# A change to a kernel

A Trainium2 kernel in Tile. Each change is traced through the code before it is run; then its result is given, and at the end why.

## The inputs

From the reference program:

~~~python
D_MODEL = 1024
BATCH = 1
SEQ = 1024
DEPTH = 2
DEC_BATCH = 1
DEC_SEQ = 64
PAST_LEN = 512
CHUNK = 64
N_EVEN = DEPTH - DEPTH // 2
N_ODD = DEPTH // 2
A_HEADS = 8
A_HEAD_DIM = D_MODEL // 16
A_WIDTH = A_HEADS * A_HEAD_DIM
A_BLOCK = 128
POOL_WINDOWS = (2, 4, 8, 16)
B_GROUPS = len(POOL_WINDOWS)
B_GROUP_DIM = D_MODEL // 8
B_WIDTH = B_GROUPS * B_GROUP_DIM
POOL_HIST = max(POOL_WINDOWS) - 1
C_WIDTH = D_MODEL // 2
C_KERNEL = 31
D_WIDTH = D_MODEL // 2
D_KERNEL = 3
EVEN_IN = 2 * A_WIDTH + B_WIDTH
ODD_IN = 2 * C_WIDTH + 3 * D_WIDTH
MIX_WIDTH = A_WIDTH + B_WIDTH
D_FF = 4 * D_MODEL
EPS = 1e-6
kernel_name = "hybrid_chunkmlp_pool_conformer_shortconv_step"
_drawn_inputs = setup_inputs
def setup_inputs(seed: int = 0) -> dict:
    key = jax.random.key(seed)
    ks = jax.random.split(key, 32)
    f32 = jnp.float32
    def nrm(k, shape, scale):
        return jax.random.normal(k, shape, f32) * scale
    return {
        "x_prompt": nrm(ks[0], (BATCH, SEQ, D_MODEL), 1.0),
        "x_sample": nrm(ks[1], (DEC_BATCH, DEC_SEQ, D_MODEL), 1.0),
        "state_pool": nrm(ks[2], (N_EVEN, DEC_BATCH, POOL_HIST, B_WIDTH), 1.0),
        "state_conv_c": nrm(ks[3], (N_ODD, DEC_BATCH, C_KERNEL - 1, C_WIDTH), 0.5),
        "state_conv_d": nrm(ks[4], (N_ODD, DEC_BATCH, D_KERNEL - 1, D_WIDTH), 1.0),
        "norm_mix_g": 1.0 + nrm(ks[5], (DEPTH, D_MODEL), 0.05),
        "norm_ffn_g": 1.0 + nrm(ks[6], (DEPTH, D_MODEL), 0.05),
        "final_norm_g": 1.0 + nrm(ks[7], (D_MODEL,), 0.05),
        "w_in_even": nrm(ks[8], (N_EVEN, D_MODEL, EVEN_IN), D_MODEL ** -0.5),
        "w_out_even": nrm(ks[9], (N_EVEN, MIX_WIDTH, D_MODEL), 0.5 * MIX_WIDTH ** -0.5),
        "a_w_s": nrm(ks[10], (N_EVEN, A_HEADS, A_BLOCK, A_BLOCK), A_BLOCK ** -0.5),
        "a_b_s": 1.0 + nrm(ks[11], (N_EVEN, A_HEADS, A_BLOCK), 0.05),
        "a_ln_g": 1.0 + nrm(ks[12], (N_EVEN, A_WIDTH), 0.05),
        "a_ln_b": nrm(ks[13], (N_EVEN, A_WIDTH), 0.02),
        "b_pool_w": nrm(ks[14], (N_EVEN, B_GROUPS, B_GROUP_DIM, B_GROUP_DIM), B_GROUP_DIM ** -0.5),
        "b_scale": 1.0 + nrm(ks[15], (N_EVEN, B_WIDTH), 0.1),
        "w_in_odd": nrm(ks[16], (N_ODD, D_MODEL, ODD_IN), D_MODEL ** -0.5),
        "w_out_odd": nrm(ks[17], (N_ODD, MIX_WIDTH, D_MODEL), 0.5 * MIX_WIDTH ** -0.5),
        "c_conv_w": nrm(ks[18], (N_ODD, C_KERNEL, C_WIDTH), C_KERNEL ** -0.5),
        "c_conv_b": nrm(ks[19], (N_ODD, C_WIDTH), 0.02),
        "c_ln_g": 1.0 + nrm(ks[20], (N_ODD, C_WIDTH), 0.05),
        "c_ln_b": nrm(ks[21], (N_ODD, C_WIDTH), 0.02),
        "d_conv_w": nrm(ks[22], (N_ODD, D_KERNEL, D_WIDTH), D_KERNEL ** -0.5),
        "w_ff1": nrm(ks[23], (DEPTH, D_MODEL, D_FF), D_MODEL ** -0.5),
        "w_ff2": nrm(ks[24], (DEPTH, D_FF, D_MODEL), 0.5 * D_FF ** -0.5),
    }
def setup_inputs(seed=0):
    import zlib
    import numpy as np
    out = dict(_drawn_inputs(seed))
    spreads = {}
    factors = {'a_b_s': 3.449, 'a_ln_b': 2.872, 'c_conv_b': 8.0, 'c_ln_g': 5.707, 'c_ln_b': 24.053}
    for name, (base, spread) in spreads.items():
        noise = np.random.default_rng([zlib.crc32(name.encode()), seed]).standard_normal(out[name].shape)
        drawn = base * np.exp(spread * noise) if base else spread * noise
        out[name] = __import__('jax').numpy.asarray(drawn.astype(out[name].dtype))
    for name, factor in factors.items():
        out[name] = (out[name] * factor).astype(out[name].dtype)
    return out
~~~

## The kernel

This version passes the check below. Parts that the changes do not touch are left out, as marked.

~~~python
from contextlib import ExitStack, nullcontext
import numpy as np
import concourse.bacc as bacc
import concourse.bass as bass
import concourse.tile as tile
from concourse import mybir
from concourse._compat import with_exitstack
from concourse.bass_utils import run_bass_kernel_spmd
F32 = mybir.dt.float32
F32R = mybir.dt.float32r
AF = mybir.ActivationFunctionType
ALU = mybir.AluOpType
P = 128
D = 1024
SEQ = 1024
DEC = 64
T = SEQ + DEC
KT = D // P
DFF = 4096
EPS = 1e-6
CH = [(0, 364), (364, 726), (726, 1088)]
NQ = 272
NH = 2 * NQ
C4 = [(NQ * i, NQ * i + NQ) for i in range(4)]
CW = 512
HB, HC, HD = 15, 30, 2
O_G = 0
O_BS = O_G + 5 * KT
O_CB = O_BS + 4
O_LG = O_CB + 4
O_LB = O_LG + 4
O_CW = O_LB + 4
O_DW = O_CW + 4 * 31
O_COR = O_DW + 4 * 3
NPAR = O_COR + 4 * 16
def segs(a, b, halo):
    out = []
    if a < SEQ:
        e = min(b, SEQ)
        out.append((0, halo + a, e - a))
    if b > SEQ:
        s = max(a, SEQ)
        out.append((s - a, 2 * halo + s, b - s))
    return out
@with_exitstack
def encoder(ctx, tc, ins, outs):
    nc = tc.nc
    act, dve, gp, pe, dma = nc.scalar, nc.vector, nc.gpsimd, nc.tensor, nc.sync
    pool = ctx.enter_context(tc.tile_pool(name="sb", bufs=1))
    uid = [0]
    stage, opened = {}, {}
    def open_side(side):
        close_side(side)
        uid[0] += 1
        es = ExitStack()
        p = es.enter_context(tc.tile_pool(name=f"{side}{uid[0]}", bufs=1, side=side, reuse_waits="tile"))
        opened[side] = es, p
    def close_side(side):
        if side in opened:
            opened.pop(side)[0].close()
    def open_psum(name, pairs):
        if stage:
            stage["exit"].close()
        es = stage["exit"] = ExitStack()
        stage["pairs"] = pairs
        stage["ps"] = es.enter_context(
            tc.tile_pool(name=f"ps{name}", bufs=1, space=bass.MemoryType.PSUM, reuse_waits="tile")
        )
    RIGHT = {"P1", "P2", "t", "raw", "FA", "vr", "sq", "RAW", "e", "cin", "dd", "wide", "yt"}
    LEFT = {"Q1", "Q2", "FB", "vl", "h", "cc"}
    def sb(shape, dt, tag, bufs):
        uid[0] += 1
        p = opened["right"][1] if tag in RIGHT else opened["left"][1] if tag in LEFT else pool
        return p.tile(shape, dt, tag=tag, bufs=bufs, name=f"{tag}_{uid[0]}")
    def p1():
        return sb([P, T], F32R, "P1", 8)
    def p2():
        return sb([P, T], F32R, "P2", 8)
    def q1(dt=F32R, n=T):
        return sb([P, n], dt, "Q1", 8)
    def q2(dt=F32R, n=T):
        return sb([P, n], dt, "Q2", 8)
    def tmp():
        return sb([P, 392], F32, "t", 7)
    def vr(n=NH):
        return sb([P, n], F32, "vr", 4)
    def vl(n=NH):
        return sb([P, n], F32, "vl", 4)
    turn = [0]
    def vs():
        turn[0] += 1
        return vl() if turn[0] % 2 else vr()
    def square_tile(n=NH):
        return sb([P, n], F32, "sq", 1)
    def raw_tile(n):
        if state["form"]:
            return sb([P, n], F32, "RAW", 2)
        return sb([P, n], F32, "raw", 2)
    def xs(n=T, dt=F32):
        return sb([P, n], dt, "X", 8)
    def psum():
        uid[0] += 1
        return stage["ps"].tile([P, 512], F32, tag="ps", bufs=5, name=f"ps_{uid[0]}")
    def psum3():
        uid[0] += 1
        return stage["ps"].tile([P, 1536], F32, tag="ps3", bufs=1, name=f"ps3_{uid[0]}")
    def pair():
        uid[0] += 1
        return stage["ps"].tile([P, 2, 512], F32, tag="pp", bufs=stage["pairs"], name=f"pp_{uid[0]}")
# ... lines 110 to 120 left out
    def col(o):
        return par[:, o : o + 1]
    def split(hi, lo, src):
        act.activation(hi, src, AF.Copy)
        dve.tensor_tensor(lo, src, hi.bitcast(F32), ALU.subtract)
    queue = []
    state = {"made": 0, "form": False}
    begun = set()
    made = {}
    SLOTS = 6
    def wslot(name, shape):
        uid[0] += 1
        return pool.tile(shape, F32R, tag="W", bufs=SLOTS, name=f"{name}_{uid[0]}")
    def plan(key, src, kind):
        queue.append((key, src, kind))
    def unit(src):
        raw = raw_tile(1024)
        wd = src.shape[1]
        dma.dma_start(out=raw[:, :wd], in_=src)
        if wd == 512:
            w = wslot("W", [P, 2, 512])
            hi, lo = w[:, 0], w[:, 1]
        else:
            hi, lo = wslot("Wh", [P, 1024]), wslot("Wl", [P, 1024])
        split(hi[:, :wd], lo[:, :wd], raw[:, :wd])
        return hi, lo
    four = {}
    def form(key, src):
        f = key[-1]
        kind, get = src
        if f == 0:
            raw, e = raw_tile(2048), sb([P, 512], F32, "e", 1)
            n = get(raw)
            if kind == "f1":
                blk = [raw[:, 512 * i : 512 * i + 512] for i in range(4)]
                four["as"] = lambda t: t
                four["e"] = e
            else:
                r = raw.rearrange("p (k b c) -> p k b c", k=4, b=4)
                blk = [r[:, :n, i, :] for i in range(4)]
                four["as"] = lambda t, n=n: t[:, : n * P].rearrange("p (k c) -> p k c", k=n)
                four["e"] = four["as"](e)
            four["blk"], four["n"] = blk, n
        a11, a12, a21, a22 = four["blk"]
        e = four["e"]
        if f == 1:
            gp.tensor_tensor(e, a21, a22, ALU.add)
            gp.tensor_tensor(a21, a11, a21, ALU.subtract)
        if f == 2:
            gp.tensor_tensor(a11, e, a11, ALU.subtract)
        if f == 5:
            gp.tensor_tensor(a12, a12, a11, ALU.subtract)
        w = wslot("W", [P, 2, 512])
        split(four["as"](w[:, 0]), four["as"](w[:, 1]), (a11, e, a11, a12, a21, a12, a22)[f])
        return w
    def slots(src, kind):
        return 2 if kind == "w" and src.shape[1] == 1024 else 1
    def ahead(n):
        while state["made"] < len(queue):
            key, src, kind = queue[state["made"]]
            if kind == "stage":
                if key not in begun:
                    return
                state["made"] += 1
                continue
            if sum(s for s, _ in made.values()) + slots(src, kind) > n:
                return
            state["made"] += 1
            made[key] = (slots(src, kind), unit(src) if kind == "w" else form(key, src))
    def take(key, depth=4):
        while key not in made:
            n = len(made)
            ahead(sum(s for s, _ in made.values()) + 2)
            assert len(made) > n, key
        got = made.pop(key)[1]
        ahead(depth)
        return got
    def mm3(ps, pairs, first=True, last=True):
        n = len(pairs)
        for i, (lh, ll, rh, rl) in enumerate(pairs):
            s, e = first and i == 0, last and i == n - 1
            pe.matmul(ps, ll, rh, start=s, stop=False)
            pe.matmul(ps, lh, rl, start=False, stop=False)
            pe.matmul(ps, lh, rh, start=False, stop=e)
    def unit_pairs(w, h, c, ks, chunks=CH):
        a, b = chunks[c]
        return [
            (w[0][:, k * P : (k + 1) * P], w[1][:, k * P : (k + 1) * P], h[0][k][:, a:b], h[1][k][:, a:b])
            for k in ks
        ]
    def width(c):
        return CH[c][1] - CH[c][0]
    acc = sb([P, T], F32, "acc", 1)
    def add_square(at, x, first, eng=dve):
        n = x.shape[1]
        if first:
            act.activation(at, x, AF.Square)
        else:
            sq = tmp()
            act.activation(sq[:, :n], x, AF.Square)
            eng.tensor_tensor(at, at, sq[:, :n], ALU.add)
    def rsqrt_of(ps, n, r):
        a = tmp()
        act.activation(r, ps[:, :n], AF.Abs_reciprocal_sqrt, bias=epst)
        dve.scalar_tensor_tensor(out=a[:, :n], in0=ps[:, :n], scalar=EPS, in1=r, op0=ALU.add, op1=ALU.mult)
        dve.scalar_tensor_tensor(out=a[:, :n], in0=a[:, :n], scalar=-0.5, in1=r, op0=ALU.mult, op1=ALU.mult)
        dve.scalar_tensor_tensor(out=r, in0=a[:, :n], scalar=1.5, in1=r, op0=ALU.add, op1=ALU.mult)
        return r
    def rms(a, b):
        ps = psum()
        pe.matmul(ps[:, : b - a], ones, acc[:, a:b], start=True, stop=True)
        return rsqrt_of(ps, b - a, acc[:, a:b])
    def gain(h, k, x, gi, a, b):
        g = col(O_G + gi * KT + k)
        hi, lo = h[0][k][:, a:b], h[1][k][:, a:b]
        act.activation(hi, x, AF.Copy, scale=g)
        dve.scalar_tensor_tensor(out=lo, in0=x, scalar=g, in1=hi.bitcast(F32), op0=ALU.mult, op1=ALU.subtract)
    def rms_half(c, t):
        ps = pair()
        a = c * NH
        r = acc[:, a : a + NH].rearrange("p (h t) -> p h t", h=2)
        for i in range(2):
            pe.matmul(ps[:, i, :NQ], ones, r[:, i], start=True, stop=True)
        ps, t = ps[:, :, :NQ], halves(t)
        act.activation(r, ps, AF.Abs_reciprocal_sqrt, bias=epst)
        dve.scalar_tensor_tensor(out=t, in0=ps, scalar=EPS, in1=r, op0=ALU.add, op1=ALU.mult)
        dve.scalar_tensor_tensor(out=t, in0=t, scalar=-0.5, in1=r, op0=ALU.mult, op1=ALU.mult)
        dve.scalar_tensor_tensor(out=r, in0=t, scalar=1.5, in1=r, op0=ALU.add, op1=ALU.mult)
        return acc[:, a : a + NH]
    def halves(t):
        return t.rearrange("p (h t) -> p h t", h=2)
    for g in (3, 2, 1, 0):
        plan(("b", g), ins["wb"][g], "w")
    for m in range(4):
        plan(("u", m), ins["wu"][m], "w")
    MS = [m for k in range(4) for m in (k, k + 4)]
    for m in MS:
        plan(("o0", m), ins["wo0"][m], "w")
    for m in MS:
        plan(("o0b", m), ins["wo0"][m][:, 512:], "w")
    for m in MS:
        plan(("o0a", m), ins["wo0"][m][:, :512], "w")
    STEPS1 = [(0, (0,)), (1, (0,)), (0, (1,)), (1, (1,))] + [(i, (0, 1)) for i in range(2, 16)]
    STEPS2 = [(2, 0, 2, (2,)), (3, 0, 3, (3,)), (1, 0, 1, ()), (0, 0, 4, (4,))]
    STEPS2 += [((w - 4) % 4, w - 4, w, (w,)) for w in range(5, 16)]
    STEPS2 = [(*s, (0, 1)) for s in STEPS2]
    STEPS2 += [(j, 12 + j, 16, (), (c,)) for c in (1, 0) for j in range(4)]
    def plan_ff(layer):
        plan(f"f{layer}", None, "stage")
        for s, (i, _) in enumerate(STEPS1):
            def get1(raw, i=i):
                dma.dma_start(out=raw, in_=ins[f"wf1_{layer}"][i])
                return 4
            for f in range(7):
                plan(("f1", layer, s, f), ("f1", get1), "form")
        for s, (j, a, b, _, _) in enumerate(STEPS2):
            def get2(raw, j=j, a=a, b=b):
                r = raw[:, : (b - a) * 512].rearrange("p (k e) -> p k e", e=512)
                dma.dma_start(out=r, in_=ins[f"wf2_{layer}"][j, a:b].rearrange("k p e -> p k e"))
                return b - a
            for f in range(7):
                plan(("f2", layer, s, f), ("f2", get2), "form")
    plan_ff(0)
    plan("m1", None, "stage")
    for j in range(4):
        plan(("cg", j), ins["wi1"][4 + j], "w")
        plan(("ca", j), ins["wi1"][j], "w")
    for j in range(4):
        plan(("dc", j), ins["wi1"][12 + j], "w")
        plan(("dx", j), ins["wi1"][16 + j], "w")
        plan(("db", j), ins["wi1"][8 + j], "w")
    for m in MS:
        plan(("o1d", m), ins["wo1d"][m], "w")
    for c in range(2):
        for m in MS:
            plan(("o1c", c, m), ins["wo1c"][m], "w")
    plan_ff(1)
    open_psum("m0", 0)
# ... lines 299 to 301 left out
    def load_piece(a, b, tiles, per):
        x0 = []
        for k0 in range(0, KT, per):
            n = min(per, KT - k0)
            t = tiles()[:, : n * (b - a)].rearrange("p (k t) -> p k t", k=n)
            dma.dma_start(out=t, in_=ins["xT"][k0 : k0 + n, :, a:b].rearrange("k p t -> p k t"))
            x0.append(t)
        return x0
    def gains(x0, a, b):
        for k, xk in enumerate(t[:, k] for t in x0 for k in range(t.shape[1])):
            gain(h, k, xk, 0, a, b)
    def squares(x0, a, b, eng=gp):
        for t in x0:
            act.activation(t, t, AF.Square)
        s = [t[:, k] for t in x0 for k in range(t.shape[1])]
        eng.tensor_tensor(acc[:, a:b], s[0], s[1], ALU.add)
        for xk in s[2:]:
            eng.tensor_tensor(acc[:, a:b], acc[:, a:b], xk, ALU.add)
    PIECES = [(0, 128), (128, 256), (256, 384), (384, 736), (736, T)]
    dma.dma_start(out=par, in_=ins["par"])
    wv, wvr = [], []
    for i in range(4):
        wvr.append(xs(1024))
        dma.dma_start(out=wvr[i], in_=ins["wv"][i])
        if i == 0:
            x0 = [load_piece(*PIECES[0], lambda: xs(1024), KT)]
    x0.append(load_piece(*PIECES[1], lambda: xs(1024), KT))
    x0.append(load_piece(*PIECES[2], lambda: xs(1024), KT))
    lnab = xs(1024)
    dma.dma_start(out=lnab, in_=ins["lnab"])
    x0.append(load_piece(*PIECES[3], lambda: q1(F32), 3))
    for i in range(4):
        wv.append((q2(n=1024), q2(n=1024)))
        split(*wv[i], wvr[i])
        if i == 0:
            gains(x0[0], *PIECES[0])
    squares(x0[0], *PIECES[0])
    vt = []
    vps = [None] * 9
    def v_product(t):
        ps = vps[t] = psum()
        o = min(t * P, T - P)
        pick = lambda hk: hk[:, o : o + P]
        mm3(
            ps,
# ... lines 347 to 355 left out
        )
    vrt = [None] * 9
    def v_ms(t):
        o = min(t * P, T - P)
        ms = psum()
        pe.matmul(ms[:, :1], acc[:, o : o + P], ones[:, :1], start=True, stop=True)
        rt = vrt[t] = sb([P, 1], F32, "rt", 4)
        dve.tensor_scalar(out=rt, in0=ms[:, :1], scalar1=EPS, scalar2=1.0, op0=ALU.add, op1=ALU.mult)
        gp.tensor_tensor(rt, rt, half, ALU.pow)
    def v_norms(t):
        ps, rt = vps[t], vrt[t]
        g = sb([P, 512], F32, "raw", 2)
        act.activation(g, ps, AF.Gelu_apprx_tanh, scale=rt)
        st = sb([P, 6], F32, "st", 2)
        dve.bn_stats(st, g)
        mv = sb([P, 2], F32, "mv", 2)
        dve.bn_aggr(mv, st)
        rs = sb([P, 1], F32, "rs", 2)
        gp.tensor_scalar(out=rs, in0=mv[:, 1:2], scalar1=EPS, scalar2=1.0, op0=ALU.add, op1=ALU.mult)
        gp.tensor_tensor(rs, rs, half, ALU.pow)
        dve.scalar_tensor_tensor(
            out=g, in0=g, scalar=mv[:, 0:1], in1=lnab[:, :512], op0=ALU.subtract, op1=ALU.mult
        )
        dve.scalar_tensor_tensor(out=g, in0=g, scalar=rs, in1=lnab[:, 512:], op0=ALU.mult, op1=ALU.add)
        if t == 8:
            dma.dma_start(out=outs["v_s"], in_=g[P - DEC :, :])
        vv = q1(F32R, 1024)
        split(vv[:, :512], vv[:, 512:], g)
        vt.append(vv)
    def gating(blks):
        j = DEC if blks[0] == 8 else P
        p3 = psum3()
        for hp in range(4):
            ps = p3[:, 512 * hp : 512 * hp + 512] if hp < 3 else psum()
            p4 = ps.rearrange("p (b h i) -> p b h i", b=2, h=2)
            for bi, blk in enumerate(blks):
                vh = vt[blk][P - j :, hp * P : (hp + 1) * P]
                vl = vt[blk][P - j :, 512 + hp * P : 512 + (hp + 1) * P]
                wh, wl = (w[:, 2 * hp : 2 * hp + 2, :] for w in ((wsh3, wsl3) if j == P else wss3))
                mm3(p4[:, bi, :, :j], [(vh, vl, wh, wl)])
            nb = len(blks)
            o = blks[0] * P
            for q in range(2):
                r = slice(64 * q, 64 * q + 64)
                dve.tensor_tensor(
                    mix[hp][r, o : o + nb * j].rearrange("p (b i) -> p b i", b=nb),
                    p4[r, :nb, q, :j],
                    bsb[r, hp * P : hp * P + j].unsqueeze(1).to_broadcast([64, nb, j]),
                    ALU.add,
                )
    v_product(0)
# ... lines 407 to 421 left out
    dma.dma_start(out=bsb, in_=ins["bsb"])
    wsh, wsl = xs(1024, F32R), xs(1024, F32R)
    wsr = sb([P, 8, P], F32, "raw", 2)
    dma.dma_start(out=wsr, in_=ins["wsT"])
# ... lines 426 to 443 left out
    wsr = sb([P, 8, DEC], F32, "raw", 2)
    dma.dma_start(out=wsr[P - DEC :], in_=ins["wsT"][:DEC, :, :DEC])
# ... lines 446 to 462 left out
    pwr = sb([P, 512], F32, "raw", 2)
    dma.dma_start(out=pwr, in_=ins["pw"])
    split(pw[:, :512], pw[:, 512:], pwr)
    NE = 2 * HB + T
# ... lines 467 to 470 left out
        dma.dma_start(out=z[:, HB + SEQ : 2 * HB + SEQ], in_=ins["spT"][g])
# ... lines 472 to 480 left out
        dma.dma_start(out=outs["pool_p"][g], in_=z[:, SEQ : SEQ + HB])
        dma.dma_start(out=outs["pool_s"][g], in_=z[:, NE - HB :])
# ... lines 483 to 499 left out
    def pool_out(g, pp):
        yb[g] = (q2(), q2())
        for c, (a, b) in enumerate(CH):
            ps = psum()
            n = b - a
            wsl_ = slice(g * P, (g + 1) * P)
            mm3(ps[:, :n], [(pw[:, wsl_], pw[:, 512 + g * P : 512 + (g + 1) * P], pp[0][:, a:b], pp[1][:, a:b])])
            hi, lo = yb[g][0][:, a:b], yb[g][1][:, a:b]
            act.activation(hi, ps[:, :n], AF.Copy, scale=col(O_BS + g))
            dve.scalar_tensor_tensor(
                out=lo, in0=ps[:, :n], scalar=col(O_BS + g), in1=hi.bitcast(F32), op0=ALU.mult, op1=ALU.subtract
            )
    parts = [None] * 4
    for g in (3, 2, 1, 0):
        parts[g] = pool_in(g)
        if g < 3:
            between.append(lambda g=g: pool_out(g + 1, parts[g + 1]))
    between.append(lambda: pool_out(0, parts[0]))
    ya = []
    def u_tile(m):
        w = take(("u", m))
        ya.append((q1(), q1()))
        for c, (a, b) in enumerate(CH):
            ps = psum()
            n = b - a
            mm3(ps[:, :n], unit_pairs(w, h, c, range(KT)))
            if between and c == 0:
                between.pop(0)()
            u = tmp()
            dve.tensor_tensor(u[:, :n], ps[:, :n], acc[:, a:b], ALU.mult)
            act.activation(u[:, :n], u[:, :n], AF.Gelu_apprx_tanh)
            dve.tensor_tensor(mix[m][:, a:b], mix[m][:, a:b], u[:, :n], ALU.mult)
            split(ya[m][0][:, a:b], ya[m][1][:, a:b], mix[m][:, a:b])
    for m in range(4):
        u_tile(m)
    x = []
    def load_x(src):
        x.clear()
        for m in range(KT):
            xm = xs()
            dma.dma_start(out=xm, in_=src[m])
            x.append(xm)
    beside = []
    def aside(n=1):
        for _ in range(n):
            if beside:
                beside.pop(0)()
    PLACE = [0, 1, 2, 3, 5, 4, 6]
    FF = {}
    def open_first():
        open_side("right")
        state["form"] = True
        for k in range(4):
            FF[0, k] = sb([P, 7, 2, NQ], F32R, "FA", 4)
    def open_second():
        open_side("left")
        vl()
        for k in (3, 2, 0, 1):
            FF[1, k] = sb([P, 7, 2, NQ], F32R, "FB", 4)
    def forms_of_x(layer, k, c):
        a = c * NH
        g = lambda k: col(O_G + (2 * layer + 1) * KT + k)
        b = []
        def put(f, n, src):
            t = FF[c, k][:, f : f + n]
            split(t[:, :, 0], t[:, :, 1], src)
        def gains_():
            for i in range(2):
                b.append(halves(vr()))
                act.activation(b[i], halves(x[k + 4 * i][:, a : a + NH]), AF.Copy, scale=g(k + 4 * i))
            b.extend([halves(vr()), halves(vr())])
        def first():
            y1, y2, u, w = b
            gp.tensor_tensor(u[:, 0], y1[:, 1], y1[:, 0], ALU.subtract)
            gp.tensor_tensor(w[:, 0], y2[:, 1], y1[:, 1], ALU.subtract)
            put(0, 1, y1[:, 0:1])
        def second():
            y1, y2, u, w = b
            gp.tensor_tensor(u[:, 1], y2[:, 1], u[:, 0], ALU.subtract)
            put(3, 2, y2)
        def third():
            y1, y2, u, w = b
            gp.tensor_tensor(w[:, 1], y2[:, 0], u[:, 1], ALU.subtract)
            put(1, 2, u)
        return [gains_, first, second, third, lambda: put(5, 2, b[3])]
    def add_out(m, c, w, t, ks):
        a = c * NH
        ps = pair()
        for i in range(2):
            o = a + i * NQ
            mm3(
                ps[:, i, :NQ],
                [
                    (
                        w[0][:, q * P : (q + 1) * P],
                        w[1][:, q * P : (q + 1) * P],
                        t[0][k][:, o : o + NQ],
                        t[1][k][:, o : o + NQ],
                    )
                    for q, k in ks
                ],
            )
        xm = halves(x[m][:, a : a + NH])
        dve.tensor_tensor(xm, xm, ps[:, :, :NQ], ALU.add)
    def add_squares(m, c):
        a = c * NH
        at, xm = acc[:, a : a + NH], x[m][:, a : a + NH]
        if m == 0:
            act.activation(at, xm, AF.Square)
        else:
            sq = square_tile()
            act.activation(sq, xm, AF.Square)
            gp.tensor_tensor(at, at, sq, ALU.add)
    def last_parts(layer, c, weights, t, ks):
        later = []
        for m in MS:
            add_out(m, c, weights(m), t, ks)
            aside(2)
            add_squares(m, c)
            aside(1)
            if m >= 4:
                (beside if c == 0 else later).extend(forms_of_x(layer, m - 4, c))
        aside(len(beside))
        beside.extend(later)
    load_x(ins["xT"])
    open_psum("f0", 4)
    open_first()
    begun.add("f0")
    mixed = [t[0] for t in ya + yb], [t[1] for t in ya + yb]
    last_parts(0, 0, lambda m: take(("o0", m)), mixed, [(k, k) for k in (4, 5, 6, 7, 0, 1, 2, 3)])
    for i, m in enumerate(MS):
        add_out(m, 1, take(("o0b", m), 5), mixed, [(k - 4, k) for k in range(4, 8)])
        if i == 1:
            rms_half(0, vr())
    last_parts(0, 1, lambda m: take(("o0a", m), 5), mixed, [(k, k) for k in range(4)])
    drp = ctx.enter_context(tc.tile_pool(name="dr", bufs=1, space=bass.MemoryType.DRAM))
    xd = [drp.tile([P, T], F32, tag=f"xd{m}", name=f"xd{m}") for m in range(KT)]
    def feed_forward(layer, done):
        open_second()
        hd = [drp.tile([4, P, NH], F32, tag=f"hd{layer}_{i}", name=f"hd{layer}_{i}") for i in range(16)]
        def products(key, cs, n, rows):
            bank = {}
            for f, (name, first) in enumerate(
                (("A", True), ("B", True), ("A", False), ("C", True), ("A", False), ("B", False), ("A", False))
            ):
                if first:
                    bank[name] = pair()
                w = take((*key, f), 5)
                for c in cs:
                    ps = bank[name][:, c, :NQ]
                    for q in range(n):
                        lh, ll = w[:, 0, q * P : q * P + P], w[:, 1, q * P : q * P + P]
                        t = FF[c, rows[q]][:, PLACE[f]]
                        hi, lo = t[:, 0], t[:, 1]
                        s, e = first and q == 0, q == n - 1
                        pe.matmul(ps, ll, hi, start=s, stop=False, skip_group_check=True)
                        pe.matmul(ps, lh, lo, start=False, stop=False, skip_group_check=True)
                        pe.matmul(ps, lh, hi, start=False, stop=e, skip_group_check=True)
                yield f, bank[name][:, cs[0] : cs[-1] + 1, :NQ]
                aside(2)
        class Hidden:
            def __init__(self, i):
                self.slot = i % 4
                b = {}
                for blk in (0, 1, 3, 2):
                    b[blk] = vs()
                    dma.dma_start(out=b[blk], in_=hd[i][blk])
                self.b = [b[blk] for blk in range(4)]
            def form(self, f):
                b11, b12, b21, b22 = self.b
                if f == 1:
                    gp.tensor_tensor(b11, b12, b11, ALU.subtract)
                    gp.tensor_tensor(b12, b22, b12, ALU.subtract)
                if f == 2:
                    gp.tensor_tensor(b11, b22, b11, ALU.subtract)
                if f == 6:
                    gp.tensor_tensor(b21, b21, b11, ALU.subtract)
                for c in range(2):
                    t = FF[c, self.slot][:, PLACE[f]]
                    split(t[:, 0], t[:, 1], (b11, b11, b11, b21, b12, b22, b21)[f][:, c * NQ : c * NQ + NQ])
        factor = acc.rearrange("p (c h t) -> p c h t", c=2, h=2)
        for s, (i, cs) in enumerate(STEPS1):
            last = Hidden(0) if s == len(STEPS1) - 1 else None
            if s == 2:
                aside(len(beside))
            z = {k: halves(vs()) for k in (0, 3, 1, 2)}
            for f, ps in products(("f1", layer, s), cs, 4, range(4)):
                v = {k: t[:, cs[0] : cs[-1] + 1] for k, t in z.items()}
                def square(k, src):
                    r = factor[:, cs[0] : cs[-1] + 1, k % 2]
                    dve.scalar_tensor_tensor(out=v[k], in0=src, scalar=0.0, in1=r, op0=ALU.max, op1=ALU.mult)
                    act.activation(v[k], v[k], AF.Square)
                    dst = hd[i][k].rearrange("p (h t) -> p h t", h=2)[:, cs[0] : cs[-1] + 1]
                    dma.dma_start(out=dst, in_=v[k])
                if f < 3:
                    act.activation(v[(0, 3, 1)[f]], ps, AF.Copy)
                elif f < 6:
                    k = (0, 3, 1)[f - 3]
                    dve.tensor_tensor(v[k], v[k], ps, ALU.add)
                    square(k, v[k])
                else:
                    square(2, ps)
                if s == 0 and f == 2:
                    rms_half(1, vs())
                if last:
                    last.form(f)
        nxt = [Hidden(1)]
        for f in range(7):
            nxt[0].form(f)
        xv = [t.rearrange("p (c h t) -> p c h t", c=2, h=2) for t in x]
        started = set()
        for s, (j, lo, hi, make, cs) in enumerate(STEPS2):
            nxt = [Hidden(i) for i in make]
            for f, ps in products(("f2", layer, s), cs, hi - lo, [k % 4 for k in range(lo, hi)]):
                m, h = ((j, 0), (j + 4, 1), (j, 1), (j, 0), (j + 4, 1), (j, 1), (j + 4, 0))[f]
                t = xv[m][:, cs[0] : cs[-1] + 1, h]
                dve.tensor_tensor(t, t, ps, ALU.add)
                if hi == 16 and f >= 3:
                    (c,) = cs
                    t, at = xv[m][:, c, h], factor[:, c, h]
                    if (c, h) not in started:
                        started.add((c, h))
                        act.activation(at, t, AF.Square)
                    else:
                        sq = square_tile(NQ)
                        act.activation(sq, t, AF.Square)
                        gp.tensor_tensor(at, at, sq, ALU.add)
                for n in nxt:
                    n.form(f)
            if hi == 16 and j == 0:
                begun.add(f"m{layer + 1}")
            if hi == 16 and j == 3:
                done(cs[0])
    h1 = [None, None]
    def norm1(c):
        a = c * NH
        t = vr if c == 1 else lambda: sb([P, NH], F32, "yt", 3)
        def one(k):
            y, xk = t(), x[k][:, a : a + NH]
            dma.dma_start(out=xd[k][:, a : a + NH], in_=xk)
            dve.scalar_tensor_tensor(
                out=y, in0=xk, scalar=col(O_G + 2 * KT + k), in1=acc[:, a : a + NH], op0=ALU.mult, op1=ALU.mult
            )
            split(h1[c][0][k], h1[c][1][k], y)
        return [lambda: rms_half(c, t())] + [lambda k=k: one(k) for k in MS]
    def after(c):
        if c == 1:
            open_side("left")
            for i in (0, 1):
                h1[1 - i] = [[sb([P, NH], F32R, "h", 32) for _ in range(KT)] for _ in range(2)]
            beside.extend([lambda: None] * 2)
        beside.extend(norm1(c))
    feed_forward(0, after)
    h = h1
    RP, RD, NP2 = (2.85, 1.65), (2.4, 1.65), 18
    NC = 2 * HC + T
    ND = 2 * HD + T
    NO = HC + T
    open_side("right")
    state["form"] = False
    cin = [sb([P, NC], F32, "cin", 4) for _ in range(4)]
    cv = [t[:, :T] for t in cin]
# ... lines 762 to 766 left out
    def last_on_act():
        return next(i for i in reversed(nc.cur_bb.bb.instructions) if i.engine == mybir.EngineType.Activation)
    def some(*rates):
        for i, q in enumerate((on_dve, on_pool)):
            credit[i] += rates[i]
            while credit[i] >= 1:
                credit[i] -= 1
                if q:
                    with tc.issue_after(last_on_act()) if q is on_pool else nullcontext():
                        q.pop(0)()
    def project(key, ps_of, rates, order=(1, 0), w=None):
        w = take(key) if w is None else w
        for c in order:
# ... lines 780 to 797 left out
    def pieces(c, t, ps, g, halo):
        g = halves(g)
        if c == 0:
            return [(halves(t[:, halo : halo + NH]), ps, g)]
        out = []
        for i in range(2):
            for s, o, n in segs(NH + i * NQ, NH + i * NQ + NQ, halo):
                out.append((t[:, o : o + n], ps[:, i, s : s + n], g[:, i, s : s + n]))
        return out
# ... lines 807 to 809 left out
        def gate(c, ps):
            sg[c] = wide()
            act.activation(halves(sg[c]), ps, AF.Sigmoid)
        def glu(c, ps):
            for o, p, g in pieces(c, z, ps, sg[c], HC):
                dve.tensor_tensor(o, p, g, ALU.mult)
        def begin():
            dve.memset(z[:, :HC], 0.0)
            dma.dma_start(out=z[:, HC + SEQ : 2 * HC + SEQ], in_=ins["scT"][j])
        def end():
            dma.dma_start(out=outs["cc_p"][j], in_=z[:, SEQ : SEQ + HC])
            dma.dma_start(out=outs["cc_s"][j], in_=z[:, NC - HC :])
# ... lines 822 to 854 left out
        at = {}
        def first(k, o):
            act.activation(o, z[:, k : k + NO], AF.Identity, scale=wk(k), bias=col(O_CB + j) if k == 0 else 0.0)
        def on_gp(k):
            at["done"] = k + 1
            if k == 0:
                at["gp"] = xs(NO)
                return first(k, at["gp"])
            o, t = at["gp"], xs(NO)
            act.activation(t, z[:, k : k + NO], AF.Copy, scale=wk(k))
            if k < 30:
                return gp.tensor_tensor(o, o, t, ALU.add)
            for s, e, n in segs(0, T, HC):
                e -= HC
                gp.tensor_tensor(cv[j][:, s : s + n], o[:, e : e + n], t[:, e : e + n], ALU.add)
# ... lines 870 to 886 left out
                    dve.tensor_tensor(c, c, at["gp"][:, e : e + n], ALU.add)
# ... lines 888 to 896 left out
        dma.dma_start(out=z[:, HD + SEQ : 2 * HD + SEQ], in_=ins["sdT"][j])
        def gate_c(c, ps):
            gc[c] = wide()
            act.activation(halves(gc[c]), ps, AF.Copy)
        def gate_x(c, ps):
            for o_, p, g in pieces(c, z, ps, gc[c], HD):
                dve.tensor_tensor(o_, p, g, ALU.mult)
        project(("dc", j), gate_c, RD)
        project(("dx", j), gate_x, RD)
        dma.dma_start(out=outs["cd_p"][j], in_=z[:, SEQ : SEQ + HD])
        dma.dma_start(out=outs["cd_s"][j], in_=z[:, ND - HD :])
# ... lines 908 to 916 left out
        def gate_b(c, ps):
            a = c * NH
            oc = o[:, a : a + NH]
            dve.tensor_tensor(halves(oc), halves(oc), ps, ALU.mult)
            split(dd[j][0][:, a : a + NH], dd[j][1][:, a : a + NH], oc)
# ... lines 922 to 927 left out
        st = {}
        def plus(o, p, q):
            gp.tensor_tensor(o, p, q, ALU.add)
        def sums():
            s = st["s"] = tmp()[:, :n]
            t = tmp()[:, :n]
            plus(s, ct[0], ct[1])
            plus(t, ct[2], ct[3])
            plus(s, s, t)
# ... lines 937 to 950 left out
        def scale():
            var = means["ps"][:, 512 * c : 512 * c + n]
            pe.matmul(var, onec, st["v"], start=True, stop=True)
            r = st["r"] = tmp()[:, :n]
            rsqrt_of(var, n, r)
        def finish_(j):
            dve.tensor_tensor(ct[j], ct[j], st["r"], ALU.mult)
            act.activation(ct[j], ct[j], AF.Silu, scale=col(O_LG + j), bias=col(O_LB + j))
            split(cc[j][0][:, a:b], cc[j][1][:, a:b], ct[j])
# ... lines 960 to 984 left out
    def finish(c):
        a = c * NH
        t = vr if c == 1 else vs
        def scaled(k):
            xk = x[k][:, a : a + NH]
            act.activation(xk, xk, AF.Copy, scale=col(O_G + 4 * KT + k))
        def one(k):
            y = t()
            eng = gp if k in (4, 6) else dve
            eng.tensor_tensor(y, x[k][:, a : a + NH], acc[:, a : a + NH], ALU.mult)
            dma.dma_start(out=outs["yT"][k, :, a : a + NH], in_=y)
        return [lambda k=k: scaled(k) for k in MS] + [lambda: rms_half(c, t())] + [lambda k=k: one(k) for k in MS]
    feed_forward(1, lambda c: beside.extend(finish(c)))
    aside(len(beside))
    close_side("left")
    close_side("right")
    stage["exit"].close()
OUTS = {
# ... lines 1003 to 1011 left out
def lay_out(i):
# ... lines 1013 to 1015 left out
    xT = np.concatenate([i["x_prompt"][0], i["x_sample"][0]], axis=0).T
    out["xT"] = c(xT).reshape(KT, P, T)
    def by_m(w):
        k, m = w.shape
        return c(w.reshape(k // P, P, m // P, P).transpose(2, 1, 0, 3)).reshape(m // P, P, k)
    we = i["w_in_even"][0]
    out["wu"] = by_m(we[:, :512])
    out["wv"] = c(we[:, 512:1024].reshape(4, 2, P, 512).transpose(0, 2, 1, 3)).reshape(4, P, 1024)
    out["wb"] = by_m(we[:, 1024:])
    out["wo0"] = by_m(i["w_out_even"][0])
    out["wi1"] = by_m(i["w_in_odd"][0])
    wo1 = i["w_out_odd"][0]
    out["wo1c"] = by_m(wo1[:512])
    out["wo1d"] = by_m(wo1[512:])
    for l in range(2):
        out[f"wf1_{l}"] = c(by_m(i["w_ff1"][l]).reshape(16, 2, P, D).transpose(0, 2, 1, 3)).reshape(16, P, 2 * D)
        w2 = i["w_ff2"][l].reshape(16, 2, P, 2, 4, P)
        out[f"wf2_{l}"] = c(w2.transpose(4, 0, 2, 3, 1, 5)).reshape(4, 16, P, 512)
    out["wsT"] = c(i["a_w_s"][0].transpose(2, 0, 1))
    out["pw"] = c(i["b_pool_w"][0].transpose(1, 0, 2)).reshape(P, 512)
    bs = i["a_b_s"][0].reshape(4, 2, 1, P)
    out["bsb"] = c(np.broadcast_to(bs, (4, 2, 64, P)).transpose(1, 2, 0, 3)).reshape(P, 512)
    ln = np.concatenate([i["a_ln_g"][0], i["a_ln_b"][0]])
    out["lnab"] = c(np.broadcast_to(ln[None], (P, 1024)))
    out["spT"] = c(i["state_pool"][0, 0].T).reshape(4, P, HB)
    out["scT"] = c(i["state_conv_c"][0, 0].T).reshape(4, P, HC)
    out["sdT"] = c(i["state_conv_d"][0, 0].T).reshape(4, P, HD)
    def cols(v):
        return v.reshape(-1, P).T
    cor = np.zeros((4, 16), np.float32)
    for g in range(4):
        w = 2 ** (g + 1)
        cor[g] = w / np.minimum(w, np.arange(16) + 1)
    out["par"] = c(
        np.concatenate(
            [
                cols(i["norm_mix_g"][0]), cols(i["norm_ffn_g"][0]),
                cols(i["norm_mix_g"][1]), cols(i["norm_ffn_g"][1]), cols(i["final_norm_g"]),
                cols(i["b_scale"][0]), cols(i["c_conv_b"][0]), cols(i["c_ln_g"][0]), cols(i["c_ln_b"][0]),
                c(i["c_conv_w"][0].reshape(31, 4, P).transpose(2, 1, 0)).reshape(P, 124),
                c(i["d_conv_w"][0].reshape(3, 4, P).transpose(2, 1, 0)).reshape(P, 12),
                np.broadcast_to(cor.reshape(1, 64), (P, 64)).astype(np.float32),
            ],
            axis=1,
# ... lines 1060 to 1062 left out
def kernel(**inputs):
    arrays = lay_out(inputs)
    nc = bacc.Bacc("TRN2", target_bir_lowering=False, num_devices=1, dynamic_dma_scratch_size=1024)
    ins = {
        n: nc.dram_tensor(f"in_{n}", a.shape, mybir.dt.from_np(a.dtype), kind="ExternalInput").ap()
        for n, a in arrays.items()
    }
    outs = {n: nc.dram_tensor(f"out_{n}", s, F32, kind="ExternalOutput").ap() for n, s in OUTS.items()}
    with tile.TileContext(nc) as tc:
        encoder(tc, ins, outs)
    r = run_bass_kernel_spmd(nc, [{f"in_{n}": a for n, a in arrays.items()}], core_ids=[0]).results[0]
    got = {n: np.asarray(r[f"out_{n}"]) for n in OUTS}
    def rows(n):
        a = got[n]
        return np.ascontiguousarray(a.reshape(512, a.shape[2]).T)[None, None]
    y = got["yT"].reshape(D, T)
    return (
        np.ascontiguousarray(y[:, :SEQ].T)[None],
# ... lines 1081 to 1090 left out
~~~

## The check

Each version is built for the chip and then run in the instruction-level simulator with its race detector on. The run must end, and the outputs must be finite and agree with the reference within bounds. A version can fail by a data race, a semaphore race, a deadlock, NaN or inf, wrong values, a read of memory that it has not written, or a refusal by the build. The simulator fills memory that was never written with NaN and refuses most reads of bytes that still belong to an earlier tile. Tile gives a tile its slot at its first write; tiles of one tag take their slots in the order in which the code first writes them, while other ready work may be reordered; a deadlock over slots is found when the kernel is built. The race detector takes semaphore waits and drains, with what follows from them, as order. Queue order serves between TensorE's matmuls and transposes, except in the row-tile case below; on another engine it does not order a compute instruction's write after an earlier compute instruction's read, whatever the distance. It also counts as data races, when nothing orders them, two engines on one PSUM bank and 32-partition quadrant, reads included; two matmuls from different row tiles of one tiling mode into one bank and quadrant; and two Pool instructions in which different Q7 cores both read or both write the same 16 partitions, the cores being counted from each operand's start partition. A wait on an engine's compute instruction covers its earlier compute instructions. Most reads of SBUF or PSUM bytes last written under another tensor's name are refused, padding included.

## Change 1, to the kernel above

~~~diff
--- before.py
+++ after.py
@@ -91,7 +91,7 @@
         turn[0] += 1
         return vl() if turn[0] % 2 else vr()
     def square_tile(n=NH):
-        return sb([P, n], F32, "sq", 1)
+        return sb([P, n], F32, "sq", 2)
     def raw_tile(n):
         if state["form"]:
             return sb([P, n], F32, "RAW", 2)
@@ -145,33 +145,19 @@
         split(hi[:, :wd], lo[:, :wd], raw[:, :wd])
         return hi, lo
     four = {}
-    def form(key, src):
+    def form(key, blocks):
         f = key[-1]
-        kind, get = src
+        n = blocks.shape[2]
         if f == 0:
-            raw, e = raw_tile(2048), sb([P, 512], F32, "e", 1)
-            n = get(raw)
-            if kind == "f1":
-                blk = [raw[:, 512 * i : 512 * i + 512] for i in range(4)]
-                four["as"] = lambda t: t
-                four["e"] = e
-            else:
-                r = raw.rearrange("p (k b c) -> p k b c", k=4, b=4)
-                blk = [r[:, :n, i, :] for i in range(4)]
-                four["as"] = lambda t, n=n: t[:, : n * P].rearrange("p (k c) -> p k c", k=n)
-                four["e"] = four["as"](e)
-            four["blk"], four["n"] = blk, n
-        a11, a12, a21, a22 = four["blk"]
-        e = four["e"]
-        if f == 1:
-            gp.tensor_tensor(e, a21, a22, ALU.add)
-            gp.tensor_tensor(a21, a11, a21, ALU.subtract)
-        if f == 2:
-            gp.tensor_tensor(a11, e, a11, ALU.subtract)
-        if f == 5:
-            gp.tensor_tensor(a12, a12, a11, ALU.subtract)
+            four["raw"], four["e"] = (sb([P, b, 512], F32, t, 2)[:, :, :n] for b, t in ((3, "RAW"), (1, "e")))
+            dma.dma_start(out=four["raw"], in_=blocks[:, 0:3])
+            dma.dma_start(out=four["e"], in_=blocks[:, 3:4])
+        raw, e = four["raw"], four["e"]
+        into, b = {1: (e, 2), 2: (e, 0), 4: (raw[:, 0:1], 3), 5: (e, 1)}.get(f, (None, None))
+        if into is not None:
+            gp.dma_start(out=into, in_=blocks[:, b : b + 1], accum_op=ALU.add)
         w = wslot("W", [P, 2, 512])
-        split(four["as"](w[:, 0]), four["as"](w[:, 1]), (a11, e, a11, a12, a21, a12, a22)[f])
+        split(w[:, 0:1, :n], w[:, 1:2, :n], (raw[:, 0:1], e, e, raw[:, 1:2], raw[:, 0:1], e, raw[:, 2:3])[f])
         return w
     def slots(src, kind):
         return 2 if kind == "w" and src.shape[1] == 1024 else 1
@@ -268,18 +254,13 @@
     def plan_ff(layer):
         plan(f"f{layer}", None, "stage")
         for s, (i, _) in enumerate(STEPS1):
-            def get1(raw, i=i):
-                dma.dma_start(out=raw, in_=ins[f"wf1_{layer}"][i])
-                return 4
+            src = ins[f"wf1_{layer}"][i].rearrange("p (b c) -> p b c", b=4)
             for f in range(7):
-                plan(("f1", layer, s, f), ("f1", get1), "form")
+                plan(("f1", layer, s, f), src, "form")
         for s, (j, a, b, _, _) in enumerate(STEPS2):
-            def get2(raw, j=j, a=a, b=b):
-                r = raw[:, : (b - a) * 512].rearrange("p (k e) -> p k e", e=512)
-                dma.dma_start(out=r, in_=ins[f"wf2_{layer}"][j, a:b].rearrange("k p e -> p k e"))
-                return b - a
+            src = ins[f"wf2_{layer}"][j, :, :, a * P : b * P].rearrange("b p c -> p b c")
             for f in range(7):
-                plan(("f2", layer, s, f), ("f2", get2), "form")
+                plan(("f2", layer, s, f), src, "form")
     plan_ff(0)
     plan("m1", None, "stage")
     for j in range(4):
@@ -366,11 +347,11 @@
         ps, rt = vps[t], vrt[t]
         g = sb([P, 512], F32, "raw", 2)
         act.activation(g, ps, AF.Gelu_apprx_tanh, scale=rt)
-        st = sb([P, 6], F32, "st", 2)
+        st = sb([P, 6], F32, "st", 1)
         dve.bn_stats(st, g)
         mv = sb([P, 2], F32, "mv", 2)
         dve.bn_aggr(mv, st)
-        rs = sb([P, 1], F32, "rs", 2)
+        rs = sb([P, 1], F32, "rs", 1)
         gp.tensor_scalar(out=rs, in0=mv[:, 1:2], scalar1=EPS, scalar2=1.0, op0=ALU.add, op1=ALU.mult)
         gp.tensor_tensor(rs, rs, half, ALU.pow)
         dve.scalar_tensor_tensor(
@@ -556,6 +537,8 @@
         vl()
         for k in (3, 2, 0, 1):
             FF[1, k] = sb([P, 7, 2, NQ], F32R, "FB", 4)
+    def less(o, p, q):
+        dve.scalar_tensor_tensor(out=o, in0=p, scalar=-1.0, in1=q, op0=ALU.mult, op1=ALU.subtract)
     def forms_of_x(layer, k, c):
         a = c * NH
         g = lambda k: col(O_G + (2 * layer + 1) * KT + k)
@@ -570,16 +553,16 @@
             b.extend([halves(vr()), halves(vr())])
         def first():
             y1, y2, u, w = b
-            gp.tensor_tensor(u[:, 0], y1[:, 1], y1[:, 0], ALU.subtract)
-            gp.tensor_tensor(w[:, 0], y2[:, 1], y1[:, 1], ALU.subtract)
+            dve.tensor_tensor(u[:, 0], y1[:, 0], y1[:, 1], ALU.subtract)
+            dve.tensor_tensor(w[:, 0], y2[:, 1], y1[:, 1], ALU.subtract)
             put(0, 1, y1[:, 0:1])
         def second():
             y1, y2, u, w = b
-            gp.tensor_tensor(u[:, 1], y2[:, 1], u[:, 0], ALU.subtract)
+            less(u[:, 1], u[:, 0], y2[:, 1])
             put(3, 2, y2)
         def third():
             y1, y2, u, w = b
-            gp.tensor_tensor(w[:, 1], y2[:, 0], u[:, 1], ALU.subtract)
+            less(w[:, 1], u[:, 1], y2[:, 0])
             put(1, 2, u)
         return [gains_, first, second, third, lambda: put(5, 2, b[3])]
     def add_out(m, c, w, t, ks):
@@ -636,7 +619,7 @@
     xd = [drp.tile([P, T], F32, tag=f"xd{m}", name=f"xd{m}") for m in range(KT)]
     def feed_forward(layer, done):
         open_second()
-        hd = [drp.tile([4, P, NH], F32, tag=f"hd{layer}_{i}", name=f"hd{layer}_{i}") for i in range(16)]
+        hd = [drp.tile([7, P, NH], F32, tag=f"hd{layer}_{i}", name=f"hd{layer}_{i}") for i in range(16)]
         def products(key, cs, n, rows):
             bank = {}
             for f, (name, first) in enumerate(
@@ -658,39 +641,30 @@
                 yield f, bank[name][:, cs[0] : cs[-1] + 1, :NQ]
                 aside(2)
         class Hidden:
-            def __init__(self, i):
-                self.slot = i % 4
-                b = {}
-                for blk in (0, 1, 3, 2):
-                    b[blk] = vs()
-                    dma.dma_start(out=b[blk], in_=hd[i][blk])
-                self.b = [b[blk] for blk in range(4)]
+            def __init__(self, i, buffer=vs):
+                self.i, self.buffer = i, buffer
             def form(self, f):
-                b11, b12, b21, b22 = self.b
-                if f == 1:
-                    gp.tensor_tensor(b11, b12, b11, ALU.subtract)
-                    gp.tensor_tensor(b12, b22, b12, ALU.subtract)
-                if f == 2:
-                    gp.tensor_tensor(b11, b22, b11, ALU.subtract)
-                if f == 6:
-                    gp.tensor_tensor(b21, b21, b11, ALU.subtract)
+                t = self.buffer()
+                dma.dma_start(out=t, in_=hd[self.i][f])
                 for c in range(2):
-                    t = FF[c, self.slot][:, PLACE[f]]
-                    split(t[:, 0], t[:, 1], (b11, b11, b11, b21, b12, b22, b21)[f][:, c * NQ : c * NQ + NQ])
+                    to = FF[c, self.i % 4][:, PLACE[f]]
+                    split(to[:, 0], to[:, 1], t[:, c * NQ : c * NQ + NQ])
         factor = acc.rearrange("p (c h t) -> p c h t", c=2, h=2)
         for s, (i, cs) in enumerate(STEPS1):
-            last = Hidden(0) if s == len(STEPS1) - 1 else None
+            last = Hidden(0, vr) if s == len(STEPS1) - 1 else None
             if s == 2:
                 aside(len(beside))
-            z = {k: halves(vs()) for k in (0, 3, 1, 2)}
+            z = {k: halves(vl() if last else vs()) for k in (0, 3, 1, 2)}
             for f, ps in products(("f1", layer, s), cs, 4, range(4)):
                 v = {k: t[:, cs[0] : cs[-1] + 1] for k, t in z.items()}
+                def keep(g, k):
+                    dst = hd[i][g].rearrange("p (h t) -> p h t", h=2)[:, cs[0] : cs[-1] + 1]
+                    dma.dma_start(out=dst, in_=v[k])
                 def square(k, src):
                     r = factor[:, cs[0] : cs[-1] + 1, k % 2]
-                    dve.scalar_tensor_tensor(out=v[k], in0=src, scalar=0.0, in1=r, op0=ALU.max, op1=ALU.mult)
+                    op = ALU.max if k < 2 else ALU.min
+                    dve.scalar_tensor_tensor(out=v[k], in0=src, scalar=0.0, in1=r, op0=op, op1=ALU.mult)
                     act.activation(v[k], v[k], AF.Square)
-                    dst = hd[i][k].rearrange("p (h t) -> p h t", h=2)[:, cs[0] : cs[-1] + 1]
-                    dma.dma_start(out=dst, in_=v[k])
                 if f < 3:
                     act.activation(v[(0, 3, 1)[f]], ps, AF.Copy)
                 elif f < 6:
@@ -699,7 +673,22 @@
                     square(k, v[k])
                 else:
                     square(2, ps)
-                if s == 0 and f == 2:
+                if f == 3:
+                    keep(0, 0)
+                if f == 4:
+                    keep(5, 3)
+                if f == 5:
+                    dve.tensor_tensor(v[0], v[0], v[1], ALU.subtract)
+                    keep(1, 0)
+                    dve.tensor_tensor(v[1], v[3], v[1], ALU.subtract)
+                    keep(4, 1)
+                if f == 6:
+                    keep(3, 2)
+                    less(v[3], v[0], v[3])
+                    keep(2, 3)
+                    less(v[2], v[3], v[2])
+                    keep(6, 2)
+                if s == 1 and f == 1:
                     rms_half(1, vs())
                 if last:
                     last.form(f)
@@ -713,7 +702,7 @@
             for f, ps in products(("f2", layer, s), cs, hi - lo, [k % 4 for k in range(lo, hi)]):
                 m, h = ((j, 0), (j + 4, 1), (j, 1), (j, 0), (j + 4, 1), (j, 1), (j + 4, 0))[f]
                 t = xv[m][:, cs[0] : cs[-1] + 1, h]
-                dve.tensor_tensor(t, t, ps, ALU.add)
+                dve.tensor_tensor(t, t, ps, ALU.subtract if f in (1, 4, 6) else ALU.add)
                 if hi == 16 and f >= 3:
                     (c,) = cs
                     t, at = xv[m][:, c, h], factor[:, c, h]
@@ -1028,9 +1017,10 @@
     out["wo1c"] = by_m(wo1[:512])
     out["wo1d"] = by_m(wo1[512:])
     for l in range(2):
-        out[f"wf1_{l}"] = c(by_m(i["w_ff1"][l]).reshape(16, 2, P, D).transpose(0, 2, 1, 3)).reshape(16, P, 2 * D)
-        w2 = i["w_ff2"][l].reshape(16, 2, P, 2, 4, P)
-        out[f"wf2_{l}"] = c(w2.transpose(4, 0, 2, 3, 1, 5)).reshape(4, 16, P, 512)
+        w1 = i["w_ff1"][l].reshape(2, 4, P, 16, 2, P).transpose(3, 2, 4, 0, 1, 5).reshape(16, P, 4, 512)
+        out[f"wf1_{l}"] = c(w1[:, :, [0, 1, 3, 2]]).reshape(16, P, 2 * D)
+        w2 = i["w_ff2"][l].reshape(16, 2, P, 2, 4, P).transpose(4, 3, 1, 2, 0, 5).reshape(4, 4, P, 16 * P)
+        out[f"wf2_{l}"] = c(w2[:, [0, 1, 3, 2]])
     out["wsT"] = c(i["a_w_s"][0].transpose(2, 0, 1))
     out["pw"] = c(i["b_pool_w"][0].transpose(1, 0, 2)).reshape(P, 512)
     bs = i["a_b_s"][0].reshape(4, 2, 1, P)
~~~

### Trace

1. Hunks in order.
- "sq" bufs 1 to 2: +2176 B, right side.
- `form`: "RAW" [P,3,512] x2, "e" [P,1,512] x2, sums by `gp.dma_start(accum_op=ALU.add)`; right side 18432 B becomes 16384 B.
- `plan_ff`: sources [p,4,n], n = 512 or (b-a)*128.
- "st", "rs" bufs 2 to 1.
- `less(o,p,q)` = -p-q on DVE.
- `forms_of_x`: Pool to DVE, signs changed.
- `hd` 4 to 7 blocks.
- `Hidden.form` loads `hd[i][f]` into a vs/vr tile.
- STEPS1: last z from "vl", `keep` stores, min for k>=2, `rms_half(1)` moved to s=1, f=1.
- STEPS2: subtract for f in (1,4,6).
- `lay_out`: block order [0,1,3,2].

2. Space. Right side: -2048 + 2176 = +128 B; the main pool loses 56 B before padding. The total cannot be formed from the printed lines; a refusal stays possible.

3. Weight layout. Old f1 blocks: index 2*mi + khalf, so a11, a12, a21, a22. New w1 axes (m16, p, mi, khalf, k4, c) give the same; [0,1,3,2] makes a11, a12, a22, a21. For w2, axes (j, b, k2, p, k16, c): block 2*b + k2 as before; columns k16*128 + c, so a*P:b*P picks rows a..b. The layout agrees.

4. Weight forms. raw = (a11, a12, a22), e = a21. Old forms: A0=a11, A1=a21+a22, A2=a21+a22-a11, A3=a12, A4=a11-a21, A5=a12-A2, A6=a22.
- f1: e = a21+a22. f2: e = a11+a21+a22. f3: a12. f4: raw0 = a11+a21. f5: e = all four. f6: a22.
Evaluating the old forms with a11, a12 negated: A0=-new0, A1=new1, A2=new2, A3=-new3, A4=-new4, A5=-new5, A6=new6. Call s = (-,+,+,-,-,-,+). The Trainium skill, DMA: Bandwidth & Descriptors, allows accumulation only from GpSimd and requires waiting for earlier accesses; the instruction is on `gp`, and `into` is a tile access, ordered by Tile after the previous `split` reads and before the next.

5. Input forms. Old: B0=b11, B1=b12-b11, B2=b22-B1, B3=b21, B4 (place 5)=b22-b12, B5 (place 4)=b22, B6=b21-B2. New: u0 = b11-b12 = -B1; u1 = -u0-b22 = B1-b22 = -B2; w0 = B4; w1 = -u1-b21 = B2-b21 = -B6. Signs t = (+,-,-,+,+,+,-). The old scheme on negated top blocks has products Pf; the new product is s*t*Pf = (-,-,-,-,-,-,-)Pf. Every output is negated: top blocks (k=0,1) come out +C, bottom blocks (k=2,3) -C. `min(src,0)*r` squared equals relu squared for k>=2. Stage 1 is right.

6. Hidden forms. v0=b11, v1=b12, v3=b22, v2=b21. keep(0)=b11, keep(5)=b22, keep(1)=b11-b12=-B1, keep(4)=b22-b12=B4, keep(3)=b21, keep(2)=-v0-v3=B1-b22=-B2, keep(6)=B2-b21=-B6. `Hidden.form` indexes by f through PLACE, matching step 5's t. Again top +C, bottom -C. In STEPS2, m=j+4 occurs at f=1,4,6 only; f=1 reads bank B alone (P1, bottom), f=0 and 2 read bank A for top. Subtraction at (1,4,6) is correct. Values agree wherever reads are ordered.

7. `rms_half(1)` moved. STEPS1: s=0 cs=(0,), s=1 cs=(0,), s=2 cs=(1,). `factor[:,1]` is first read at s=2, after s=1. Does it follow the squares of half 1? `add_squares(m,1)` ends in `last_parts`, earlier. PSUM "pp" has 4 pairs: at s=1, f=1, banks A, B live plus rms is 3; C comes at f=3. Fits.

8. Slots of vl/vr around s=0,1. A slot is taken at first write. `beside` holds later forms for c=1: 20 entries, each k taking four vr tiles, all four slots. `aside(2)` runs after each f: s=0 consumes 14, s=1 the remaining 6. `turn` starts at 0; z per step is vl, vr, vl, vr for k = 0, 3, 1, 2 when turn is even. So z3 and z2 are vr. Write order at s=0, layer 0 (code order), group k=0 = y1,y2,u,w:
- f0: z0 (vl). aside: gains0 writes y1,y2; first0 writes u,w, reads y1 last. vr live: y2,u,w after y1's release.
- f1: z3 (vr) takes y1's slot. aside: second0 (y2 last read by put), third0 reads y2[:,0], u put. Frees y2, u.
- f2: aside: put w0 frees w; gains1 y1,y2. Live: z3,y1,y2.
- f3: aside: first1 writes u (4th), then w needs a fifth slot.

9. The fifth slot at f3. Live vr: z3, y1, y2, u; w's write `w[:,0] = y2[:,1]-y1[:,1]` reads y1 and y2, u is read later. Only z3 can free. Is `beside` really starting at entry 0 here? `last_parts` for c=1 ends with `beside.extend(later)`, 20 entries, and `open_second` consumes none; the lines between are all printed. So yes. In the old code z3 was last read by the store at f=4, which needs only products on FF[0] and bank B, independent of group 1; the scheduler could run it and free the slot. In the new code z3 lives to f=6: `less(v[3], v[0], v[3])`, keep(2,3), and `less(v[2], v[3], v[2])`, which reads v3 and needs v2.

10. Can v2 be written? z2 is a vr tile whose first write is `square(2, ps)` at f=6. Tiles of one tag are first written in code order, so z2 follows group 1's w (f3 aside), group 2's y1,y2 (entry 10, f5 aside: entries 10, 11) and u,w. So z3's release needs z2 written, z2 needs w1 written first, and w1 needs a slot held by z3, y1, y2 or u. y1 and y2 are read by w's write. u is read in second1 and third1: `less(u[:,1], u[:,0], y2[:,1])` needs no w; `put(1,2,u)` needs no w; but third1's `less(w[:,1], u[:,1], y2[:,0])` reads u and writes w. So u cannot be released before w is written. The cycle is closed.

11. Parity check. `vs` is used before only by unseen lines possibly; if turn were odd, z0 and z1 would be vr, z3 and z2 vl. Then z0 is written at f0 before group 0's four tiles, living to f6, dependent only on vl tiles and z1 (vr, written f2, after group 0's w): z0 is read with v1 at f5, and group 0's w needs a slot while z0,y1,y2,u are live. That is the same cycle. The printed callers before layer 0 use `vr()` only, so parity is even; either way the slots lock. The old `rms_half(1, vs())` at s=0, f=2 was the fifth call, a vl tile, and did not affect this.

12. Remaining places. Last step: `last.form(f)` reads hd[0][f], stored at s=0 and s=2, uses vr while z uses vl; FF[c,0] place is overwritten after product f. "st", "rs" with one slot are consumed inside each `v_norms`. Partial "RAW" views with n<512 are written before read over the same columns.

13. Weighing. Arithmetic and layouts hold. The vr slot cycle at s=0 of layer 0 follows from the first-write order on every schedule and is found at build. A space refusal or an objection to the accumulating DMA could come earlier but is not shown by the lines. Forecast: deadlock over "vr" slots.

Verdict before the run: it deadlocks (chance of passing: 14 in 100).

### Result

The version deadlocked.

~~~text
DeadlockException: Deadlock detected!
Tile vr_419_2995 (needed by I-3018, InstTensorTensor from kernel.py::557) is waiting for a slot of tag 'vr' of pool 'right277' (bufs=4); all of that tag's slots are held by vr_402_2914, vr_416_2990, vr_417_2992, vr_418_2994.
Tile RAW_475_3467 (needed by I-3469, InstDMACopy from kernel.py::153) is waiting for a slot of tag 'RAW' of pool 'right277' (bufs=2); all of that tag's slots are held by RAW_443_3172, RAW_459_3322.
Tile e_476_3468 (needed by I-3470, InstDMACopy from kernel.py::154) is waiting for a slot of tag 'e' of pool 'right277' (bufs=2); all of that tag's slots are held by e_444_3173, e_460_3323.
Tile pp_457_3305 (needed by I-3309, InstMatmult from kernel.py::638) is waiting for a slot of tag 'pp' of pool 'psf0' (bufs=4); all of that tag's slots are held by pp_405_2917, pp_433_3114, pp_439_3140, pp_455_3287.
Tile W_450_3261 (needed by I-3262, InstActivation from kernel.py::124) is waiting for a slot of tag 'W' of pool 'sb' (bufs=6); all of that tag's slots are held by W_434_3116, W_440_3141, W_445_3176, W_447_3199, W_448_3219, W_449_3238.
If the tiles on a line above must be live at the same time, raise bufs= for their tag or give some of them another tag.
  line 1061, in kernel: with tile.TileContext(nc) as tc:
~~~

## Trying a fix

Steps 8 to 10 found it: `vr_419`, awaited at line 557, is the second group's `w`. `vr_402` is `z[3]`; `vr_416`, `vr_417` and `vr_418` are `y1`, `y2` and `u`. While `beside` writes "vr" tiles, the long-lived `z` tiles must all come from "vl".

~~~diff
--- before.py
+++ after.py
@@ -655,5 +655,5 @@
             if s == 2:
                 aside(len(beside))
-            z = {k: halves(vl() if last else vs()) for k in (0, 3, 1, 2)}
+            z = {k: halves(vl() if last or s < 2 else vs()) for k in (0, 3, 1, 2)}
             for f, ps in products(("f1", layer, s), cs, 4, range(4)):
                 v = {k: t[:, cs[0] : cs[-1] + 1] for k, t in z.items()}
~~~

All 20 entries of `beside` run within steps 0 and 1, so each group has the four "vr" slots to itself. The four `z` tiles fill "vl". The tile of `rms_half(1, vs())`, also "vl" in layer 0, is released before `z[2]` is written in step 1. No tile size changes. The accumulating DMAs, with their small scratch, remain an untested risk that the deadlock may have hidden. Chance of passing: 68 in 100.

The patched version passed the check.

The build's deadlock is gone, and the version passed; it was not run on a chip. The patch cures the fault and keeps every part of the change. It gives up room for overlap: steps 0 and 1 now share four "vl" slots for `z`. "must all come from "vl"" is stricter than the rule: only a `z` tile whose release waits for a later "vr" tile locks. With `z[3]` in "vl", nothing after the first write of `z[2]` at f=6 of step 0 that its release waits for needs a later "vr" tile (not run alone). "also "vl" in layer 0" rested on left-out lines that may advance `turn`; the holder `vr_402` bears it out. In the full run the accumulating DMAs and the space passed too.

## Why change 1 failed

The rule comes from the check's statement: a tile gets its slot at its first write, and tiles of one tag are first written in code order. A tile must not wait, for its release, on a later tile of its tag that needs its slot.

Before the change, `z[3]` was last read by its store at f=4, which needs no later "vr" tile, so its slot could come back for the deferred group.

The condition `s < 2` also covers step 1, where the last group would meet the same lock (not run alone).

On a chip. The build stops while the instructions are being ordered, so no program exists and nothing reaches a chip.

The trace in hindsight. Steps 8 to 10 decided it, with the right cause.

Step 2 is false in "the main pool loses 56 B": one "st" slot of 24 B and one "rs" slot of 4 B make 28 B. Step 8 is false in "y2 last read by put": the last read is `third`'s `less(w[:, 1], u[:, 1], y2[:, 0])`. Step 9 is false in "needs only products on FF[0] and bank B": bank B feeds `z[3]` at f=1, but the add at f=4 that the store waits for reads bank A. None of these changes the cycle.

Step 11's parity rested partly on left-out lines; holder vr_402, three ids before pp_405, fits `z[3]` and even parity. The patched version keeps the accumulating DMA, sign scheme and pool sizes, which settles those doubts for the build and simulator only.

To carry over. When a change adds a late read that extends a tile's life, count the live tiles of its tag at each first write, including work deferred through a queue such as `beside`. Check whether the tile's release now depends on a same-tag tile that the code writes later.
